# A change to a kernel

A Trainium2 kernel in raw Bass. Each change is traced through the code before it is run; then its result is given, and at the end why.

## The inputs

From the reference program:

~~~python
D_MODEL = 2048
BATCH = 1
SEQ = 512
DEPTH = 1
DEC_BATCH = 8
DEC_SEQ = 4
PAST_LEN = 1024
PAGE_SIZE = 128
N_HEADS = 8
HEAD_DIM = 128
ATTN_WIDTH = N_HEADS * HEAD_DIM
ROT_DIM = HEAD_DIM // 4
ROPE_THETA = 500000.0
IDX_HEADS = 16
IDX_DIM = 64
IDX_ROT_DIM = IDX_DIM // 4
TOPK_MAX = 256
Q_BLOCK = 128
POOL_WINDOWS = (2, 4, 8, 16)
N_POOL_GROUPS = len(POOL_WINDOWS)
POOL_WIDTH = D_MODEL - ATTN_WIDTH
POOL_GROUP_DIM = POOL_WIDTH // N_POOL_GROUPS
POOL_STATE = max(POOL_WINDOWS) - 1
MIX_WIDTH = ATTN_WIDTH + POOL_WIDTH
IN_SPLITS = (ATTN_WIDTH, ATTN_WIDTH, ATTN_WIDTH, ATTN_WIDTH,
             IDX_HEADS * IDX_DIM, IDX_DIM, IDX_HEADS, POOL_WIDTH, POOL_WIDTH)
IN_COLS = sum(IN_SPLITS)
DEEPNORM_ALPHA = (2 * DEPTH) ** 0.25
DEEPNORM_BETA = (8 * DEPTH) ** -0.25
LN_EPS = 1e-5
kernel_name = 'hybrid_dsa_pool_decode_step'
_drawn_inputs = setup_inputs
def setup_inputs(seed: int = 0) -> dict:
    key = jax.random.key(seed)
    ks = jax.random.split(key, 13)
    n_pages = PAST_LEN // PAGE_SIZE
    n_pool = (DEC_BATCH * n_pages * 5) // 4
    f32 = jnp.float32
    x_prompt = jax.random.normal(ks[0], (BATCH, SEQ, D_MODEL), f32)
    x_sample = jax.random.normal(ks[1], (DEC_BATCH, DEC_SEQ, D_MODEL), f32)
    cache_k = jax.random.normal(ks[2], (DEPTH, n_pool, PAGE_SIZE, N_HEADS, HEAD_DIM), f32)
    cache_v = jax.random.normal(ks[3], (DEPTH, n_pool, PAGE_SIZE, N_HEADS, HEAD_DIM), f32)
    cache_kidx = jax.random.normal(ks[4], (DEPTH, n_pool, PAGE_SIZE, IDX_DIM), f32)
    state_pool = jax.random.normal(ks[5], (DEPTH, DEC_BATCH, POOL_STATE, POOL_WIDTH), f32)
    page_table = jax.random.permutation(ks[6], n_pool)[:DEC_BATCH * n_pages].reshape(DEC_BATCH, n_pages).astype(jnp.int32)
    col_scale = np.ones((IN_COLS,), np.float32)
    col_scale[2 * ATTN_WIDTH:3 * ATTN_WIDTH] = DEEPNORM_BETA
    w_in = jax.random.normal(ks[7], (DEPTH, D_MODEL, IN_COLS), f32) * (D_MODEL ** -0.5) * jnp.asarray(col_scale)
    w_pool = jax.random.normal(ks[8], (DEPTH, N_POOL_GROUPS, POOL_GROUP_DIM, POOL_GROUP_DIM), f32) * (POOL_GROUP_DIM ** -0.5)
    pool_scale = 1.0 + 0.1 * jax.random.normal(ks[9], (DEPTH, POOL_WIDTH), f32)
    w_out = jax.random.normal(ks[10], (DEPTH, MIX_WIDTH, D_MODEL), f32) * (MIX_WIDTH ** -0.5) * DEEPNORM_BETA
    ln_g = 1.0 + 0.02 * jax.random.normal(ks[11], (DEPTH, D_MODEL), f32)
    ln_b = 0.02 * jax.random.normal(ks[12], (DEPTH, D_MODEL), f32)
    return {'x_prompt': x_prompt, 'x_sample': x_sample, 'cache_k': cache_k, 'cache_v': cache_v,
            'cache_kidx': cache_kidx, 'state_pool': state_pool, 'page_table': page_table,
            'w_in': w_in, 'w_pool': w_pool, 'pool_scale': pool_scale, 'w_out': w_out,
            'ln_g': ln_g, 'ln_b': ln_b}
def setup_inputs(seed=0):
    import zlib
    import numpy as np
    out = dict(_drawn_inputs(seed))
    spreads = {}
    factors = {'cache_k': 3.447,
     'cache_v': 2.674,
     'cache_kidx': 3.067,
     'pool_scale': 3.187,
     'ln_g': 2.904,
     'ln_b': 2.906}
    for name, (base, spread) in spreads.items():
        noise = np.random.default_rng([zlib.crc32(name.encode()), seed]).standard_normal(out[name].shape)
        drawn = base * np.exp(spread * noise) if base else spread * noise
        out[name] = __import__('jax').numpy.asarray(drawn.astype(out[name].dtype))
    for name, factor in factors.items():
        out[name] = (out[name] * factor).astype(out[name].dtype)
    return out
~~~

## The kernel

This version passes the check below. Parts that the changes do not touch are left out, as marked.

~~~python
from contextlib import ExitStack
import concourse.bass as bass
from concourse import mybir
ALU = mybir.AluOpType
ACT = mybir.ActivationFunctionType
AX = mybir.AxisListType
F32 = mybir.dt.float32
F32R = mybir.dt.float32r
BF16 = mybir.dt.bfloat16
I32 = mybir.dt.int32
P = 128
D = 2048
# ... lines 13 to 15 left out
NT = 4
NS = NB * NT
T = NP_ + NS
HT = T // 2
TT = NP_ // P
H = 8
IH = 16
ID = 64
PAGES = 8
PAST = PAGES * P
L = PAST + NS
TOPK_P = 128
TOPK_S = 256
ROUND = 8
GROUPS = 4
WINDOWS = (2, 4, 8, 16)
# ... lines 32 to 37 stand in the diff
EPS = 1e-5
MASKED = -1e30
PICKED = -3e38
Q0, K0, V0, GA0, QI0, KI0, U0, GB0 = 0, 1024, 2048, 3072, 4096, 5120, 5200, 6224
KW = 80
HU = KC // 2
TRI = [0, 128, 384, 768, 1280]
# ... lines 45 to 50 left out
class Turn:
    def __init__(self, slot, before):
        self.slot, self.full, self.free, self.read = slot, before + 1, before + 1, before + 2
# ... lines 54 to 56 left out
class Banks:
    def __init__(self, banks):
        self.used = dict.fromkeys(banks, 0)
    def stage(self, names, banks, times=1):
        assert times == 1 or len(names) % len(banks) == 0, len(names)
        step = len(names) // len(banks)
        table = {name: (banks[k % len(banks)], self.used[banks[k % len(banks)]] + k // len(banks))
                 for k, name in enumerate(names)}
        assert len(table) == len(names)
        for k in range(len(names)):
            self.used[banks[k % len(banks)]] += times if times == 1 else 0
        for b in banks if times > 1 else ():
            self.used[b] += times * step
        def at(name, i=None, ago=0):
            b, n = table[name]
            return Turn(b, n if i is None else i * step + (n - ago * step))
        return at
class Steps:
    def __init__(self, eng, sem):
        self.eng, self.sem, self.done, self.i, self.per = eng, sem, 0, None, 0
    def value(self):
        return self.done if self.i is None else self.i * self.per + self.done
    def step(self, ins):
        ins.then_inc(self.sem, 1)
        self.done += 1
# ... lines 82 to 88 left out
def layer_program(nc, x_prompt, x_sample, cache_k, cache_v, cache_kidx, state_pool, page_table,
                  w_in, w_pool, pool_scale, w_out, ln_g, ln_b, square, idx_rot, head_rot, windows,
                  y_prompt, y_sample, p_k, p_v, p_kidx, p_pool, s_k, s_v, s_kidx, s_pool):
    ds = bass.ds
    ctx = ExitStack()
    with ctx:
        def sem(name):
            return ctx.enter_context(nc.semaphore(name))
        def sems(name, n):
            return [sem(f"{name}{j}") for j in range(n)]
        def sb(name, shape, dt=F32, where=ctx):
            return where.enter_context(nc.sbuf_tensor(name, shape, dt))
# ... lines 101 to 108 left out
        qS = sb("qS", [P, H, NS])
        kS = sb("kS", [P, H, NS])
        vS = sb("vS", [NS, H, P])
        gateS = sb("gateS", [P, H, NS])
        sq = sb("sq", [P, 288])
        ident, causal, newmask = sq[:, 0:P], sq[:, P:2 * P], sq[0:NS, 256:288]
        pageT = sb("pageT", [1, NB * PAGES], I32)
        halfscale = sb("halfscale", [P, H])
        stat = sb("stat", [P, 32])
        outer = ExitStack()
        scoreS = sb("scoreS", [NS, L], F32, outer)
# ... lines 120 to 127 left out
        with ExitStack() as s:
# ... lines 129 to 133 left out
            kiPage = sb("kiPage", [P, NB * PAGES, ID], F32, s)
            kiPT = sb("kiPT", [P, 2, 4, P], F32, s)
            scoreST = sb("scoreST", [P, PAGES, NS], F32, s)
            scoreSTn = sb("scoreSTn", [NS, NS], F32, s)
            qiS = sb("qiS", [P, 2, IH, NS], F32, s)
            qiN = sb("qiN", [P, H, NS], F32, s)
            kiN = sb("kiN", [P, 5, ID], F32, s)
        with ExitStack() as s:
            qT = sb("qT", [P, 2, T], F32, s)
            kT = sb("kT", [P, 2, T], F32, s)
            vN = sb("vN", [P, 2, TT, P], F32, s)
            kN = sb("kN", [P, 5, P], F32, s)
            gate = sb("gate", [P, 2, T], F32, s)
            tanhC = sb("tanhC", [P, T], F32, s)
            prob = sb("prob", [P, TRI[4]], F32, s)
# ... lines 149 to 158 stand in the diff
            win = sb("win", [P, 2, UW], F32, s)
            pooledS = sb("pooledS", [P, 2, NS], F32, s)
            wp = sb("wp", [P, 2, 256], F32, s)
            hist = sb("hist", [NB * HIST, 2, P], F32, s)
            uN = hist[0:NS]
# ... lines 164 to 170 stand in the diff
            mv = sb("mv", [P, 5, 2], F32, s)
            std = sb("std", [P, 5], F32, s)
        flat = mixed[:].rearrange("p k t -> p (k t)")
        gbc, bbc = flat[:, 0:D], flat[:, D:2 * D]
        acc = [ctx.enter_context(nc.psum_tensor(f"acc{j}", [P, 2, 512], F32)) for j in range(2)]
        four = (4, 5, 6, 7)
        bank = {j: ctx.enter_context(nc.psum_tensor(f"bank{j}", [P, 512], F32)) for j in four}
        dropD = nc.dram_tensor("dropD", [NS, L], F32, kind="Internal").ap()
# ... lines 179 to 186 left out
        bank_free = {j: sem(f"bank_free{j}") for j in four}
# ... lines 188 to 204 left out
        drop_ready = sem("drop_ready")
# ... lines 206 to 209 left out
        dve_steps = sem("dve_steps")
# ... lines 211 to 213 left out
        drop_out = sem("drop_out")
        mask_in = sems("mask_in", 2)
        pad_ready = sem("pad_ready")
        k_in = sems("k_in", 2)
        v_in = sems("v_in", 4)
        v_free = sems("v_free", 4)
# ... lines 220 to 225 stand in the diff
        pooled_ready = sem("pooled_ready")
        un_sent = sem("un_sent")
        mix_high = sem("mix_high")
        mix_low = sem("mix_low")
# ... lines 230 to 240 left out
        banks = Banks(four)
        xb = banks.stage([f"x{t}{q}" for t in range(TT + 1) for q in range(4)], four)
        ab = banks.stage(["wi"], four)
        def rt(place):
            return [f"{place}{e}{t}" for e in range(2) for t in (1, 2, 3)]
        rb = banks.stage([*rt("r0"), *rt("r1")], four, 4)
        zb = banks.stage(["T0", "T1", "ki", "kis", *rt("z"), *(u for n in range(NB) for u in (f"R{n}", f"T{n + 2}")
                                                               if u not in ("T8", "T9"))], four)
        nb = banks.stage(["Rn", "S0", "S1", "Sn"], four)
        def c_uses(X):
            return [f"{u}{X}" for u in ("P0", "P1", "O0", "P2", "O1", "P3", "O2", "O3")]
        cb = banks.stage(["v0", "vs0", "v1", "vs1", "k0", "ks0", "S00", "S10", "S20", "S30", "k1", "ks1",
# ... lines 253 to 262 stand in the diff
            return bank[b.slot]
        def stand_alone(eng):
            eng.sem_inc(apart, 1)
        block = ctx.enter_context(nc.Block())
# ... lines 267 to 269 left out
        def _(sp):
            def load_unit(view, half, col, t, width=P):
                sp.wait_ge(stage_ready[t.slot], t.free)
                stand_alone(sp)
                sp.dma_start(rawW[:, t.slot, :, 0:width],
                             view[:, half * HU:(half + 1) * HU, ds(col, width)]).then_inc(w_landed[t.slot], 16)
# ... lines 276 to 283 left out
            sp.dma_start(s_pool[0, :, 0:HIST - NT, :], state_pool[0, :, NT:HIST, :]).then_inc(spool_sent, 16)
# ... lines 285 to 288 left out
            def load_page(cache, dst, page, done):
                sp.dma_start(dst, cache[ds(page, 1)].rearrange("a p n -> p (a n)")).then_inc(done, 16)
# ... lines 291 to 294 left out
            with sp.Fori(0, 4) as i:
                for j in range(2):
                    load_tile(w_view, QI0 + (2 * i + j) * P, TILE_A + j, i, 2)
                    for q in range(4):
                        b = xb(f"x{TT}{q}")
                        sp.wait_ge(bank_free[b.slot], b.read)
# ... lines 301 to 327 left out
            sp.wait_ge(bank_free[b.slot], b.read)
# ... lines 329 to 333 left out
            def group(g, last):
                def pool_loads():
                    b = bb("m1s", g, ago=1)
                    sp.wait_ge(bank_full[b.slot], b.full)
                    stand_alone(sp)
                    sp.wait_ge(un_sent, 64 * g + 32)
                    for j in range(2):
                        sp.dma_start(hist[:, j, :], state_pool[0].rearrange("b r c -> (b r) c")[:, ds((2 * g + j) * P, P)]
                                     ).then_inc(hist_in[j], 16)
                    sp.dma_start(wp[:], w_pool[0, ds(g, 1)].rearrange("g (c p) d -> p (g c) d", p=P)).then_inc(wp_in, 16)
                def mask(X):
# ... lines 345 to 353 stand in the diff
                    sp.wait_ge(v_free[t.slot], t.free)
                    load_page(cv, vPage[:, t.slot, :, :].rearrange("p h d -> p (h d)"), page, v_in[t.slot])
                def unit(j):
                    tile, half = 2 + j // 2, j % 2
# ... lines 358 to 392 left out
            for name in ("m1p", "m1s"):
                b = bb(name, GROUPS - 1)
                sp.wait_ge(bank_free[b.slot], b.read)
            sp.wait_ge(un_sent, 32 * (2 * GROUPS + 1))
# ... lines 397 to 415 left out
            sp.wait_ge(kn_sent, 32 * (H + 1))
            sp.wait_ge(vn_sent[0], 32 * (H // 2 + 1))
            sp.wait_ge(vn_sent[1], 32 * (H // 2 + 1))
            sp.wait_ge(un_sent, 32 * (2 * GROUPS + 1))
        @block.gpsimd
        def _(pool):
# ... lines 422 to 433 left out
            pool.tensor_tensor(y[:, 1, :], y[:, 1, :], gbc, ALU.mult).then_inc(pool_steps, 1)
            pool.wait_ge(pool_steps, 1)
            pool.tensor_tensor(y[:, 1, :], y[:, 1, :], bbc, ALU.add).then_inc(y_ready[1], 1)
            pool.wait_ge(y_scaled, 1)
            pool.tensor_tensor(y[:, 3, :], y[:, 3, :], bbc, ALU.add).then_inc(y_ready[3], 1)
        @block.scalar
        def _(act):
            def high(tile, half, i=None, per=0, width=P):
# ... lines 442 to 447 left out
                act.activation(wH[:, t.slot, :, 0:width], rawW[:, t.slot, :, 0:width],
                               ACT.Copy).then_inc(high_ready[t.slot], 1)
# ... lines 450 to 455 left out
            def out_of(b, dst, src):
                act.activation(dst, src, ACT.Copy).then_inc(bank_free[b.slot], 1)
# ... lines 458 to 463 left out
            for t in range(TT + 1):
# ... lines 465 to 468 left out
                for q in range(4):
                    b = xb(f"x{t}{q}")
                    src = bank_wait(act, b)[:, 0:4 * n]
                    act.activation(actH[:, 4 * q:4 * q + 4, t * P:t * P + n],
                                   src.rearrange("p (k t) -> p k t", k=4), ACT.Copy).then_inc(x_high, 1)
            for q in range(4):
                b = xb(f"x{TT}{q}")
                act.wait_ge(bank_free[b.slot], b.read)
# ... lines 477 to 481 left out
            act.activation(halves(kiT[0:ID, :]), src[0:ID], ACT.Copy).then_inc(copied, 1)
# ... lines 483 to 533 left out
            with act.Fori(0, 4) as i:
                def values(X):
# ... lines 536 to 540 left out
                    out_of(b2, vS[:, ds(2 * i + X, 1), :].rearrange("p a d -> p (a d)"), bank_wait(act, b2)[0:NS, 0:P])
                    act.wait_ge(bank_free[b.slot], b.read)
                    act.dma_start(p_v[0, 0, :, ds(2 * i + X, 1), :].rearrange("(t p) a d -> p t (a d)", p=P),
                                  vN[:, X, :, :]).then_inc(vn_sent[X], 16)
                    act.wait_ge(bank_free[b2.slot], b2.read)
                    act.dma_start(s_v[0, :, :, ds(2 * i + X, 1), :].rearrange("b t a d -> (b t) (a d)"),
                                  vS[:, ds(2 * i + X, 1), :].rearrange("p a d -> p (a d)")).then_inc(vn_sent[X], 16)
                def keys(X):
                    b, b2 = cb(f"k{X}", i), cb(f"ks{X}", i)
                    src = bank_wait(act, b)
                    act.wait_ge(kn_sent, 64 * i + 32 * X + 32)
                    out_of(b, kN[:, 0:TT, :].rearrange("p t d -> p (t d)"), src[:])
                    out_of(b2, kN[0:NS, TT, :], bank_wait(act, b2)[0:NS, 0:P])
                def keys_out(X):
                    b, b2 = cb(f"k{X}", i), cb(f"ks{X}", i)
                    act.wait_ge(bank_free[b.slot], b.read)
                    act.dma_start(p_k[0, 0, :, ds(2 * i + X, 1), :].rearrange("(t p) a d -> p t (a d)", p=P),
                                  kN[:, 0:TT, :]).then_inc(kn_sent, 16)
                    act.wait_ge(bank_free[b2.slot], b2.read)
# ... lines 560 to 563 left out
                def exps(X):
                    for t in range(TT):
                        b = cb(f"S{t}{X}", i)
                        act.wait_ge(bank_free[b.slot], b.read)
                        pr = prob[:, TRI[t]:TRI[t + 1]]
                        act.activation(pr, pr, ACT.Exp, bias=stat[:, t:t + 1], scale=-1.0,
                                       accum_out=stat[:, 8 + t:9 + t]).then_inc(exp_ready, 1)
                def probs_turned(X, tiles):
                    for t in tiles:
                        b = cb(f"P{t}{X}", i)
                        src = bank_wait(act, b)
                        if t >= 2:
                            bank_wait(act, cb(f"O{t - 2}{X}", i))
                        out_of(b, probT[:, t % 2, 0:t + 1, :].rearrange("p s t -> p (s t)"), src[:, 0:(t + 1) * P])
                for j in range(8):
# ... lines 579 to 606 left out
                    act.activation(halves(dst), src, ACT.Copy).then_inc(copied, 1)
# ... lines 608 to 615 left out
            for t in range(TT):
                b = cb(f"O{t}1", 3)
                act.wait_ge(bank_free[b.slot], b.read)
            act.wait_ge(kn_sent, 32 * (H + 1))
            for X in range(2):
                act.wait_ge(vn_sent[X], 32 * (H // 2 + 1))
            act.activation(stat[:, 30:31], halfscale[:, 0:1], ACT.Copy).then_inc(c_done, 1)
            act.wait_ge(drop_ready, 1)
            act.dma_start(dropD, scoreS[:]).then_inc(drop_out, 16)
            with act.Fori(0, GROUPS) as g:
                def keys_copied(X, lo, hi):
                    for n in range(lo, hi, 2):
                        b = bb(f"K{n}{'ab'[X]}", g)
                        out_of(b, kPT[:, 1, :, :].rearrange("p h k -> p (h k)"), bank_wait(act, b)[:])
                def sample_view(ap, lo, hi):
                    return ap[:, HIST + NP_:UW].rearrange("p (b r) -> p b r", b=NB)[:, :, lo:hi]
                def history(t):
                    b = bb(f"h{t}", g)
                    src = bank_wait(act, b)[:, 0:NB * HIST].rearrange("p (b r) -> p b r", b=NB)
                    act.wait_ge(pooled_ready, 2 * g + t + 1)
                    out_of(b, sample_view(U[:, t], 0, HIST), src)
                def copy_tile(t):
                    src, copied = projected(TILE_B + t, g, 4)
                    if t < 2:
                        if t == 0:
                            bank_wait(act, bb("m1s", g, ago=1))
# ... lines 642 to 644 left out
                        act.activation(sample_view(U[:, t], HIST, UE),
                                       src[:, 1, NP_ - HT:HT].rearrange("p (b r) -> p b r", b=NB),
                                       ACT.Copy).then_inc(copied, 1)
                    else:
                        if t == 3:
                            act.wait_ge(gate_ready, H + 2 * g + 1)
                        act.activation(halves(rot[:]), src, ACT.Tanh, scale=0.5)
                        act.activation(halves(raw[:, t - 2]), src, ACT.Copy).then_inc(copied, 1)
                def last_rows(t):
                    b = bb(f"u{t}", g)
                    src = bank_wait(act, b)
                    act.wait_ge(un_sent, 64 * g + 32 * t + 32)
                    act.activation(uN[0:HIST, 0, :], src[0:HIST, 0:P], ACT.Copy)
                    out_of(b, uN[:, 1, :], src[0:NS, P:2 * P])
                    act.wait_ge(bank_free[b.slot], b.read)
                    col = ds((2 * g + t) * P, P)
                    act.dma_start(p_pool[0, 0, :, col], uN[0:HIST, 0, :]).then_inc(un_sent, 16)
                    act.dma_start(s_pool[0, :, HIST - NT:HIST, col], uN[:, 1, :]).then_inc(un_sent, 16)
                for X in range(2):
# ... lines 664 to 666 left out
                    else:
                        last_rows(1)
                    high(TILE_B + 2 * X + 2, 0, g, 4)
                    keys_copied(X, 9, 13)
                    if X == 0:
# ... lines 672 to 692 stand in the diff
                b = bb(name, GROUPS - 1)
                act.wait_ge(bank_free[b.slot], b.read)
            b = bb("OTb", GROUPS - 1)
            act.wait_ge(bank_free[b.slot], b.read)
            for k in range(KC):
                act.activation(actH[:, k, :], mixed[:, k, :], ACT.Copy).then_inc(mix_high, 1)
            with act.Fori(0, 7) as i:
                for j in range(2):
                    high(TILE_D + j + 2, 0, i, 2)
                    src, copied = projected(TILE_D + j, i, 2)
                    act.activation(halves(raw[:, j]), src, ACT.Copy).then_inc(copied, 1)
                    high(TILE_D + j + 2, 1, i, 2)
            for j in range(2):
                src, copied = projected(TILE_D + 14 + j)
                act.activation(halves(raw[:, j]), src, ACT.Copy).then_inc(copied, 1)
# ... lines 708 to 710 left out
            for t in range(TT + 1):
                n = P if t < TT else NS
                act.activation(y[0:n, t, :], y[0:n, t, :], ACT.Identity, bias=stat[0:n, 8 + t:9 + t],
                               scale=stat[0:n, t:t + 1]).then_inc(norm_ready, 1)
        @block.tensor
        def _(pe):
# ... lines 717 to 723 left out
            def unit(tile, half, i=None, per=0, width=P, quarters=(0, 1), chunk_ready=None):
                t, u = turn(tile, 2, i, per), turn(2 * tile + half, 4, i, 2 * per)
                if 0 in quarters:
                    pe.wait_ge(stage_ready[u.slot], u.read)
# ... lines 728 to 742 left out
            def take(b):
                pe.wait_ge(bank_free[b.slot], b.free)
                return bank[b.slot]
            def full(b, last):
                last.then_inc(bank_full[b.slot], 1)
            def copied(tile, i=None, per=0):
                t = turn(tile, 2, i, per)
                pe.wait_ge(acc_copied[t.slot], t.read)
# ... lines 751 to 765 left out
            for q in range(4):
                b = xb(f"x{TT}{q}")
                pe.wait_ge(bank_free[b.slot], b.read)
# ... lines 769 to 791 left out
            def pages_turned(n):
                b = zb(f"T{n}")
                dst = take(b)
                for a in range(PAGES // 2):
                    at = n * PAGES + 2 * a
                    last = pe.transpose(dst[:, a * P:(a + 1) * P], kiPage[:, at:at + 2, :].rearrange("p a d -> p (a d)"), ident)
                full(b, last)
            pe.wait_ge(kip_in, 16 * NB * PAGES)
# ... lines 800 to 808 left out
            pe.wait_ge(qi_ready, H + 1)
# ... lines 810 to 812 left out
            for n in range(NB):
                b, b2 = zb(f"T{n}"), zb(f"R{n}")
                dst = take(b2)
                pe.wait_ge(bank_free[b.slot], b.read)
# ... lines 817 to 826 left out
            pe.wait_ge(bank_free[b.slot], b.read)
# ... lines 828 to 835 left out
            with pe.Fori(0, 4) as i:
# ... lines 837 to 856 left out
                def values_of(X, t):
                    bv, bp, b = cb(f"v{X}", i), cb(f"P{t}{X}", i), cb(f"O{t}{X}", i)
                    dst = take(b)
                    pe.wait_ge(bank_free[bv.slot], bv.read)
                    pe.wait_ge(bank_free[bp.slot], bp.read)
# ... lines 862 to 900 left out
            with pe.Fori(0, GROUPS) as g:
                def quarter(X, n):
                    unit(TILE_B + 2 * X + n // 4, n // 2 % 2, g, 4, quarters=(n % 2,))
                def key_pages(X, beside):
                    def turned(n):
                        pair, hp = n // 4, n % 4
# ... lines 907 to 909 left out
                        b = bb(f"K{n}{'ab'[X]}", g)
                        dst = take(b)
                        for e in range(2):
                            for a in range(2):
                                last = pe.transpose(dst[:, (2 * e + a) * P:(2 * e + a + 1) * P],
                                                    kPage[:, 1 - k.slot, a, 2 * hp + e, :], ident)
                        full(b, last)
                    def products(n):
                        pair, hp = n // 4, n % 4
                        b, st = bb(f"K{n}{'ab'[X]}", g), b67(f"S{pair // 2}{'ab'[X]}", g)
                        pe.wait_ge(bank_free[b.slot], b.read)
                        if n == 0:
                            pe.wait_ge(pad_ready, 2 * g + X + 1)
                        if n % 8 == 0:
# ... lines 924 to 932 stand in the diff
                    for n in range(16):
                        if n + 1 < 16:
                            turned(n + 1)
                        beside(n)
                        products(n)
                def new_keys(X):
# ... lines 939 to 985 stand in the diff
                    dst = take(b)
                    pe.wait_ge(hist_in[t], 16 * g + 16)
                    full(b, pe.transpose(dst[:, 0:NB * HIST], hist[:, t, :], ident[0:NB * HIST, 0:NB * HIST]))
                def last_rows(t):
                    b = bb(f"u{t}", g)
                    dst = take(b)
                    copied(TILE_B + t, g, 4)
                    pe.transpose(dst[0:HIST, 0:P], U[:, t, NP_:NP_ + HIST], ident)
                    full(b, pe.transpose(dst[0:NS, P:2 * P], newU[:, t, :], ident))
# ... lines 995 to 1049 left out
        def _(dve):
            own = Steps(dve, dve_steps)
            n = 0
            for t in range(TT + 1):
                m = P if t < TT else NS
                for q in range(4):
# ... lines 1056 to 1058 left out
                    at = (slice(None), slice(4 * q, 4 * q + 4), slice(t * P, t * P + m))
                    dve.tensor_tensor(actL[at], bank[b.slot][:, 0:4 * m].rearrange("p (k t) -> p k t", k=4),
                                      actH[at].bitcast(F32), ALU.subtract).then_inc(bank_free[b.slot], 1)
# ... lines 1062 to 1070 left out
            def copied(tile, i=None, per=0):
                t = turn(tile, 2, i, per)
                dve.wait_ge(acc_copied[t.slot], t.read)
# ... lines 1074 to 1082 left out
            dve.tensor_copy(wiN[:, :, 2:2 + IH], bank_wait(dve, b)[:, 0:3 * IH].rearrange("p (t h) -> p t h", t=3)
                            ).then_inc(bank_free[b.slot], 1)
            dve.wait_ge(bank_free[b.slot], b.read)
            own.wait()
            def add_head(b, before, t, r, h):
                sc = scoreP[:, TRI[t] - P:TRI[t + 1] - P]
                dve.wait_ge(relu_full[r.slot], r.full)
                dve.wait_ge(bank_free[before.slot], before.read)
# ... lines 1091 to 1106 left out
            dve.wait_ge(qi_ready, H + 1)
# ... lines 1108 to 1113 left out
            for b in behind[-3:]:
                dve.wait_ge(bank_free[b.slot], b.read)
            for t in (1, 2, 3):
                at = TRI[t + 1] - 2 * P
# ... lines 1118 to 1147 left out
            dve.tensor_reduce(scoreSTn[:], v.rearrange("p h t -> p t h"), AX.X, ALU.add).then_inc(bank_free[b.slot], 1)
            for half in range(2):
                b = nb(f"S{half}")
                dve.tensor_copy(scoreS[:, 512 * half:512 * (half + 1)], bank_wait(dve, b)[0:NS, :]
                                ).then_inc(bank_free[b.slot], 1)
            b = nb("Sn")
            dve.tensor_tensor(scoreS[:, PAST:L], bank_wait(dve, b)[0:NS, 0:NS], newmask, ALU.add
                              ).then_inc(bank_free[b.slot], 1)
            dve.wait_ge(bank_free[b.slot], b.read)
# ... lines 1157 to 1173 left out
            with dve.Fori(0, 4) as i:
# ... lines 1175 to 1178 left out
                def softmax(X):
                    for t in range(TT):
                        b = cb(f"S{t}{X}", i)
                        src = bank_wait(dve, b)
                        stand_alone(dve)
                        dve.tensor_tensor_reduce(prob[:, TRI[t]:TRI[t + 1]], src[:, 0:(t + 1) * P],
                                                 keepP[:, TRI[t]:TRI[t + 1]], -SCALE, 3e38, ALU.add, ALU.min,
                                                 stat[:, t:t + 1]).then_inc(bank_free[b.slot], 1)
                    for t in range(TT):
# ... lines 1188 to 1191 left out
                        dve.tensor_scalar(pr, pr, stat[:, 16 + t:17 + t], None, ALU.mult).then_inc(prob_ready, 1)
                def gated(X, tiles):
                    for t in tiles:
                        b = cb(f"O{t}{X}", i)
                        cols = slice(t * P, (t + 1) * P)
                        dve.scalar_tensor_tensor(mixed[:, ds(2 * i + X, 1), cols].rearrange("p a t -> p (a t)"),
                                                 bank_wait(dve, b)[:, 0:P], 0.5, gate[:, X, cols],
                                                 ALU.mult, ALU.mult).then_inc(bank_free[b.slot], 1)
# ... lines 1200 to 1223 left out
                gated(1, range(TT))
                own.leave(4)
            own.wait()
            dve.tensor_scalar(scoreS[:], scoreS[:], PICKED / 1.5, MASKED, ALU.is_gt, ALU.mult).then_inc(drop_ready, 1)
# ... lines 1228 to 1258 stand in the diff
                    dve.wait_ge(wtab_in, 16)
                    u, src = U[:, t, :], U[:, t, :]
                    for lv in range(4):
                        lo, w = (2 << lv) - 1, 1 << lv
                        dst = win[:, lv % 2, :]
                        own.step(dve.scalar_tensor_tensor(dst[:, lo:UW], src[:, lo - w:UW - w], wtab[:, ds(g * WT + lv, 1)],
                                                          src[:, lo:UW], ALU.mult, ALU.add))
                        own.wait()
                        src = dst
                    inv = wtab[:, ds(g * WT + 4, 1)]
                    samples = lambda ap: ap[:, HIST + NP_:UW].rearrange("p (b r) -> p b r", b=NB)[:, :, HIST:UE]
                    dve.scalar_tensor_tensor(pooledS[:, t, :].rearrange("p (b r) -> p b r", b=NB),
                                             samples(src), inv, samples(u), ALU.mult, ALU.subtract)
                    b = bb(f"u{t}", g)
                    dve.wait_ge(bank_full[b.slot], b.full)
                    dve.scalar_tensor_tensor(u[:, 2 * HIST:HIST + NP_], src[:, 2 * HIST:HIST + NP_], inv,
                                             u[:, 2 * HIST:HIST + NP_], ALU.mult, ALU.subtract)
                    first = win[:, 0, HIST:2 * HIST]
                    own.step(dve.tensor_tensor(first, src[:, HIST:2 * HIST], wtab[:, ds(g * WT + 5, HIST)], ALU.mult))
# ... lines 1278 to 1280 left out
                def make_gate(t):
                    copied(TILE_B + 2 + t, g, 4)
                    dve.scalar_tensor_tensor(raw[:, t, :], rot[:], 1.0, raw[:, t, :], ALU.add, ALU.mult
                                             ).then_inc(gate_ready, 1)
                for X in range(2):
                    queries(X)
                    keys_copied(X)
                    softmax(X)
                    pool_inputs(X)
                    if X == 1:
# ... lines 1291 to 1297 stand in the diff
                dve.wait_ge(gate_ready, 2 * g + H + 2)
                for e in range(2):
                    for part, cols in (("p", slice(0, NP_)), ("s", slice(NP_, T))):
                        b = bb(f"m{e}{part}", g)
                        dve.scalar_tensor_tensor(mixed[:, ds(H + 2 * g + e, 1), cols].rearrange("p a t -> p (a t)"),
                                                 bank_wait(dve, b)[:, 0:cols.stop - cols.start],
                                                 halfscale[:, ds(2 * g + e, 1)], raw[:, e, cols],
                                                 ALU.mult, ALU.mult).then_inc(bank_free[b.slot], 1)
                own.leave(GROUPS)
# ... lines 1307 to 1311 left out
            def residual(d, j, i):
                b = yb(f"yp{j}", i)
                at = y[:, 0:TT, ds(d * P, P)]
                dve.scalar_tensor_tensor(at, at, ALPHA, bank_wait(dve, b)[:].rearrange("p (t c) -> p t c", t=TT),
                                         ALU.mult, ALU.add).then_inc(bank_free[b.slot], 1)
                b = yb(f"ys{j}", i)
                at = y[0:NS, TT, ds(d * P, P)]
                dve.scalar_tensor_tensor(at, at, ALPHA, bank_wait(dve, b)[0:NS, 0:P], ALU.mult, ALU.add
                                         ).then_inc(bank_free[b.slot], 1)
                dve.wait_ge(bank_free[b.slot], b.read)
# ... lines 1322 to 1337 left out
            dve.tensor_scalar(mv[:, :, 1], mv[:, :, 1], EPS, None, ALU.add).then_inc(var_ready, 1)
# ... lines 1339 to 1344 left out
            for t in (0, 2, 3, 4):
# ... lines 1346 to 1353 left out
                dve.tensor_tensor(y[0:m, t, :], y[0:m, t, :], bbc[0:m], ALU.add).then_inc(y_ready[t], 1)
def rotation(dim, rotated, rows):
    import numpy as np
    half = rotated // 2
# ... lines 1358 to 1405 left out
~~~

## The check

Each version is built for the chip and then run in the instruction-level simulator with its race detector on. The run must end, and the outputs must be finite and agree with the reference within bounds. A version can fail by a data race, a semaphore race, a deadlock, NaN or inf, wrong values, a read of memory that it has not written, or a refusal by the build. The simulator fills memory that was never written with NaN and refuses most reads of bytes that still belong to an earlier tile.

## Change 1, to the kernel above

~~~diff
--- before.py
+++ after.py
@@ -32,6 +32,8 @@
 HIST = 15
 UE = HIST + NT
 UW = HIST + NP_ + NB * UE
+QUARTERS, SPAN = 4, P // 4
+HALF = H // QUARTERS
 SCALE = 128.0 ** -0.5
 ISCALE = 1.0 / 32.0
 ALPHA = 2.0 ** 0.25
@@ -149,10 +151,10 @@
             probT = sb("probT", [P, 2, TT, P], F32, s)
         outer.close()
         with ExitStack() as s:
-            probS = sb("probS", [NS, L], F32, s)
+            probS = sb("probS", [P, L], F32, s)
             vPage = sb("vPage", [P, 4, H, P], F32, s)
             kPT = sb("kPT", [P, 2, 2, 2 * P], F32, s)
-            qPad = sb("qPad", [P, 2, H * (NS + NT)], F32, s)
+            qPad = sb("qPad", [P, 2, HALF * (P + NT)], F32, s)
             probST = sb("probST", [P, PAGES, NS], F32, s)
             probSTn = sb("probSTn", [NS, NS], F32, s)
             U = sb("U", [P, 2, UW], F32, s)
@@ -164,7 +166,7 @@
             newU = sb("newU", [P, 2, NS], F32, s)
             wtab = sb("wtab", [P, GROUPS * WT], F32, s)
             kPage = sb("kPage", [P, 2, 2, H, P], F32, s)
-            outS = probS[0:NT, 0:H * P].rearrange("p (h d) -> p h d", h=H)
+            outS = probS[:, 0:HALF * P].rearrange("p (a d) -> p a d", a=HALF)
         with ExitStack() as s:
             y = sb("y", [P, 5, D], F32, s)
             bn = sb("bn", [P, 5, KC, 6], F32, s)
@@ -220,6 +222,7 @@
         max_ready = sem("max_ready")
         exps_ready = sem("exps_ready")
         probS_ready = sem("probS_ready")
+        probS_clear = sem("probS_clear")
         hist_in = sems("hist_in", 2)
         wtab_in = sem("wtab_in")
         wp_in = sem("wp_in")
@@ -253,10 +256,12 @@
                           *c_uses(0), "S01", "S11", "S21", "S31", *c_uses(1)], four, 4)
         def key_uses(X, lo, hi):
             return [f"K{n}{X}" for n in range(lo, hi)]
+        def probs_uses(X):
+            return [f"Pt{n}{X}" for n in range(3)]
         bb = banks.stage([*key_uses("a", 0, 9), "h0", *key_uses("a", 9, 13), "h1", *key_uses("a", 13, 16), "Sna", "u0",
-                          "Pta", "OTa", *key_uses("b", 0, 9), "u1", *key_uses("b", 9, 16), "Snb", "Ptb", "OTb",
-                          "m0p", "m0s", "m1p", "m1s"], (4, 5), GROUPS)
-        b67 = banks.stage([f"{w}{half}{X}" for X in "ab" for w in "SO" for half in range(2)], (6, 7), GROUPS)
+                          *probs_uses("a"), "OTa", *key_uses("b", 0, 9), "u1", *key_uses("b", 9, 16), "Snb",
+                          *probs_uses("b"), "OTb", "m0p", "m0s", "m1p", "m1s"], (4, 5), GROUPS)
+        b67 = banks.stage([f"{w}{X}" for X in "ab" for w in ("S0", "S1", "O")], (6, 7), GROUPS)
         yb = banks.stage(["yp0", "ys0", "yp1", "ys1"], four, 8)
         def bank_wait(eng, b):
             eng.wait_ge(bank_full[b.slot], b.full)
@@ -345,9 +350,12 @@
                     b = bb("OTa", g) if X else bb("OTb", g, ago=1)
                     sp.wait_ge(bank_full[b.slot], b.full)
                     sp.wait_ge(drop_out, 16)
-                    stand_alone(sp)
-                    sp.dma_start(probS[:], dropD[ds((2 * g + X) * NT, NT), :].unsqueeze(0).to_broadcast([H, NT, L])
-                                 ).then_inc(mask_in[X], 16)
+                    sp.wait_ge(probS_clear, 1)
+                    for j in range(QUARTERS):
+                        stand_alone(sp)
+                        sp.dma_start(probS[SPAN * j:SPAN * j + HALF * NT, :],
+                                     dropD[ds((2 * g + X) * NT, NT), :].unsqueeze(0).to_broadcast([HALF, NT, L])
+                                     ).then_inc(mask_in[X], 16)
                 def value_page(X, p):
                     t = turn(8 * X + p, 4, g, 16)
                     page = page_number(cv, (2 * g + X) * PAGES + p)
@@ -672,21 +680,24 @@
                         history(1)
                     keys_copied(X, 13, 16)
                     act.wait_ge(max_ready, 2 * g + X + 1)
-                    act.activation(probS[:], probS[:], ACT.Exp, bias=stat[0:NS, 20:21], scale=-1.0,
-                                   accum_out=stat[0:NS, 21:22]).then_inc(exps_ready, 1)
+                    act.activation(probS[:], probS[:], ACT.Exp, bias=stat[:, 20:21], scale=-1.0,
+                                   accum_out=stat[:, 21:22]).then_inc(exps_ready, 1)
                     copy_tile(2 * X)
                     high(TILE_B + 2 * X + 2, 1, g, 4)
                     if X == 0:
                         last_rows(0)
-                    b = bb(f"Pt{'ab'[X]}", g)
-                    src = bank_wait(act, b)
-                    act.activation(probST[:].rearrange("p a t -> p (a t)"), src[:, 0:PAGES * NS], ACT.Copy)
-                    out_of(b, probSTn[:], src[0:NS, PAGES * NS:(PAGES + 1) * NS])
+                    for n in range(3):
+                        b = bb(f"Pt{n}{'ab'[X]}", g)
+                        src = bank_wait(act, b)
+                        if n < 2:
+                            out_of(b, probST[:, 4 * n:4 * n + 4, :].rearrange("p a (j r) -> p (a j) r", j=QUARTERS),
+                                   src[:].rearrange("p (a r) -> p a r", r=SPAN)[:, :, 0:HALF * NT])
+                        else:
+                            out_of(b, probSTn[:].rearrange("p (j r) -> p j r", j=QUARTERS),
+                                   src[0:NS, 0:P].rearrange("p (j r) -> p j r", j=QUARTERS)[:, :, 0:HALF * NT])
                     high(TILE_B + 2 * X + 3, 0, g, 4)
-                    for half in range(2):
-                        b = b67(f"O{half}{'ab'[X]}", g)
-                        out_of(b, outS[:, 4 * half:4 * half + 4, :].rearrange("p h d -> p (h d)"),
-                               bank_wait(act, b)[0:NT, :])
+                    b = b67(f"O{'ab'[X]}", g)
+                    out_of(b, outS.rearrange("p a d -> p (a d)"), bank_wait(act, b)[:, 0:HALF * P])
                     copy_tile(2 * X + 1)
                     high(TILE_B + 2 * X + 3, 1, g, 4)
             for name in ("m1p", "m1s"):
@@ -924,9 +935,10 @@
                             take(st)
                         for e in range(2):
                             h = 2 * hp + e
-                            last = pe.matmul(bank[st.slot][0:NS, pair % 2 * 256:pair % 2 * 256 + 256],
+                            at = h % QUARTERS * SPAN
+                            last = pe.matmul(bank[st.slot][at:at + SPAN, pair % 2 * 256:pair % 2 * 256 + 256],
                                              qPad[:, X, h * NS:(h + 1) * NS], kPT[:, n % 2, e, :],
-                                             start=(h == 0), stop=(h == H - 1))
+                                             start=(h < QUARTERS), stop=(h >= QUARTERS))
                         if n % 8 == 7:
                             full(st, last)
                     turned(0)
@@ -939,47 +951,56 @@
                     b = bb(f"Sn{'ab'[X]}", g)
                     dst = take(b)
                     for h in range(H):
-                        last = pe.matmul(dst[0:NS, 0:NS], qPad[:, X, h * NS:(h + 1) * NS], kS[:, h, :],
-                                         start=(h == 0), stop=(h == H - 1))
+                        at = h % QUARTERS * SPAN
+                        last = pe.matmul(dst[at:at + SPAN, 0:NS], qPad[:, X, h * NS:(h + 1) * NS], kS[:, h, :],
+                                         start=(h < QUARTERS), stop=(h >= QUARTERS))
                     full(b, last)
                 def probs_turned(X):
-                    b = bb(f"Pt{'ab'[X]}", g)
-                    dst = take(b)
-                    pe.wait_ge(probS_ready, 2 * g + X + 1)
-                    stand_alone(pe)
-                    for p in range(PAGES):
-                        pe.transpose(dst[:, p * NS:(p + 1) * NS], probS[:, p * P:(p + 1) * P], ident[0:NS, 0:NS])
-                    full(b, pe.transpose(dst[0:NS, PAGES * NS:(PAGES + 1) * NS], probS[:, PAST:L], ident[0:NS, 0:NS]))
+                    for n in range(3):
+                        b = bb(f"Pt{n}{'ab'[X]}", g)
+                        dst = take(b)
+                        if n == 0:
+                            pe.wait_ge(probS_ready, 2 * g + X + 1)
+                            stand_alone(pe)
+                        if n < 2:
+                            for p in range(4):
+                                last = pe.transpose(dst[:, p * P:(p + 1) * P],
+                                                    probS[:, (4 * n + p) * P:(4 * n + p + 1) * P], ident)
+                        else:
+                            last = pe.transpose(dst[0:NS, 0:P], probS[:, PAST:L], ident)
+                        full(b, last)
                 def value_pages(X, lo, hi):
-                    outs = [b67(f"O{half}{'ab'[X]}", g) for half in range(2)]
+                    o = b67(f"O{'ab'[X]}", g)
                     def products(h, probs, values, start, stop):
-                        return pe.matmul(bank[outs[h // 4].slot][0:NT, h % 4 * P:(h % 4 + 1) * P], probs, values,
-                                         start=start and h % 4 == 0, stop=stop and h % 4 == 3, skip_group_check=True)
+                        a, j = h // QUARTERS, h % QUARTERS
+                        return pe.matmul(bank[o.slot][j * SPAN:j * SPAN + NT, a * P:(a + 1) * P], probs, values,
+                                         start=start and a == 0, stop=stop and a == HALF - 1, skip_group_check=True)
+                    def column(h):
+                        a, j = h // QUARTERS, h % QUARTERS
+                        return slice((j * HALF + a) * NT, (j * HALF + a + 1) * NT)
                     if lo == 0:
-                        for b in outs:
-                            take(b)
-                        bp = bb(f"Pt{'ab'[X]}", g)
-                        pe.wait_ge(bank_free[bp.slot], bp.read)
+                        take(o)
+                        for n in (1, 2):
+                            bp = bb(f"Pt{n}{'ab'[X]}", g)
+                            pe.wait_ge(bank_free[bp.slot], bp.read)
                     for p in range(lo, hi):
                         v = turn(8 * X + p, 4, g, 16)
                         pe.wait_ge(v_in[v.slot], 16 * v.full)
                         for h in range(H):
-                            last = products(h, probST[:, p, h * NT:(h + 1) * NT], vPage[:, v.slot, h, :], p == 0, False)
+                            last = products(h, probST[:, p, column(h)], vPage[:, v.slot, h, :], p == 0, False)
                         last.then_inc(v_free[v.slot], 1)
                     if hi == PAGES:
                         for h in range(H):
-                            last = products(h, probSTn[:, h * NT:(h + 1) * NT], vS[:, h, :], False, True)
-                            if h % 4 == 3:
-                                full(outs[h // 4], last)
+                            last = products(h, probSTn[:, column(h)], vS[:, h, :], False, True)
+                        full(o, last)
                 def output_turned(X):
                     b = bb(f"OT{'ab'[X]}", g)
                     dst = take(b)
-                    for half in range(2):
-                        o = b67(f"O{half}{'ab'[X]}", g)
-                        pe.wait_ge(bank_free[o.slot], o.read)
+                    o = b67(f"O{'ab'[X]}", g)
+                    pe.wait_ge(bank_free[o.slot], o.read)
                     stand_alone(pe)
-                    for h in range(H):
-                        last = pe.transpose(dst[:, h * NT:(h + 1) * NT], outS[:, h, :], ident[0:NT, 0:NT])
+                    for a in range(HALF):
+                        last = pe.transpose(dst[:, a * P:(a + 1) * P], outS[:, a, :], ident)
                     full(b, last)
                 def history(t):
                     b = bb(f"h{t}", g)
@@ -1228,31 +1249,34 @@
             dve.wait_ge(c_done, 1)
             own.step(dve.memset(U[:, :, 0:HIST], 0.0))
             own.step(dve.memset(qPad[:], 0.0))
+            dve.memset(probS[:], 0.0).then_inc(probS_clear, 1)
             own.wait()
             with dve.Fori(0, GROUPS) as g:
                 own.enter(g, 2 * 6)
                 def queries(X):
-                    dve.tensor_copy(qPad[:, X, :].rearrange("p (h c) -> p h c", h=H)[:, :, 0:NT],
-                                    qS[:, :, ds((2 * g + X) * NT, NT)]).then_inc(pad_ready, 1)
+                    dve.tensor_copy(qPad[:, X, :].rearrange("p (a c) -> p a c", a=HALF)[:, :, 0:P]
+                                    .rearrange("p a (j r) -> p a j r", j=QUARTERS)[:, :, :, 0:NT],
+                                    qS[:, :, ds((2 * g + X) * NT, NT)].rearrange("p (a j) t -> p a j t", a=HALF)
+                                    ).then_inc(pad_ready, 1)
                 def keys_copied(X):
                     for n in range(0, 16, 2):
                         b = bb(f"K{n}{'ab'[X]}", g)
                         dve.tensor_copy(kPT[:, 0, :, :].rearrange("p h k -> p (h k)"), bank_wait(dve, b)[:]
                                         ).then_inc(bank_free[b.slot], 1)
                 def softmax(X):
-                    dve.wait_ge(mask_in[X], 16 * g + 16)
+                    dve.wait_ge(mask_in[X], 16 * QUARTERS * (g + 1))
                     parts = ((b67(f"S0{'ab'[X]}", g), 0, 512), (b67(f"S1{'ab'[X]}", g), 512, PAST), (bb(f"Sn{'ab'[X]}", g), PAST, L))
                     for n, (b, lo, hi) in enumerate(parts):
                         src = bank_wait(dve, b)
                         stand_alone(dve)
-                        dve.tensor_tensor_reduce(probS[:, lo:hi], src[0:NS, 0:hi - lo], probS[:, lo:hi], -SCALE, 3e38,
-                                                 ALU.add, ALU.min, stat[0:NS, 16 + n:17 + n]).then_inc(bank_free[b.slot], 1)
+                        dve.tensor_tensor_reduce(probS[:, lo:hi], src[:, 0:hi - lo], probS[:, lo:hi], -SCALE, 3e38,
+                                                 ALU.add, ALU.min, stat[:, 16 + n:17 + n]).then_inc(bank_free[b.slot], 1)
                     dve.wait_ge(bank_free[b.slot], b.read)
-                    dve.tensor_reduce(stat[0:NS, 20:21], stat[0:NS, 16:19], AX.X, ALU.min).then_inc(max_ready, 1)
+                    dve.tensor_reduce(stat[:, 20:21], stat[:, 16:19], AX.X, ALU.min).then_inc(max_ready, 1)
                     dve.wait_ge(exps_ready, 2 * g + X + 1)
-                    own.step(dve.reciprocal(stat[0:NS, 22:23], stat[0:NS, 21:22]))
+                    own.step(dve.reciprocal(stat[:, 22:23], stat[:, 21:22]))
                     own.wait()
-                    dve.tensor_scalar(probS[:], probS[:], stat[0:NS, 22:23], None, ALU.mult
+                    dve.tensor_scalar(probS[:], probS[:], stat[:, 22:23], None, ALU.mult
                                       ).then_inc(probS_ready, 1)
                 def pool_inputs(t):
                     copied(TILE_B + t, g, 4)
@@ -1291,7 +1315,7 @@
                         make_gate(0)
                     b = bb(f"OT{'ab'[X]}", g)
                     dve.scalar_tensor_tensor(mixed[:, 0:H, ds(NP_ + (2 * g + X) * NT, NT)],
-                                             bank_wait(dve, b)[:, 0:NS].rearrange("p (h t) -> p h t", h=H), 0.5,
+                                             bank_wait(dve, b)[:, 0:HALF * P].rearrange("p (h r) -> p h r", r=SPAN)[:, :, 0:NT], 0.5,
                                              gateS[:, :, ds((2 * g + X) * NT, NT)], ALU.mult, ALU.mult
                                              ).then_inc(bank_free[b.slot], 1)
                 make_gate(1)
~~~

### Trace

**Step 1. The hunks in order.**
- Constants: QUARTERS=4, SPAN=32, HALF=2.
- Allocation: probS goes from [32,1056] to [128,1056], qPad to 2×132 columns per X, and outS becomes a view of probS[:,0:256].
- Semaphore `probS_clear` is new.
- Banks: stage `bb` gets Pt0..Pt2 per X, and `b67` gets S0, S1, O per X.
- SP: `mask` waits `probS_clear` and issues four DMAs of 8 rows each.
- ACT: Exp on 128 rows, three Pt copies into probST/probSTn, one O copy into outS.
- - PE: score products write quadrants, new keys likewise, nine transposes in three bank turns, value products go to one bank, two output transposes.
- DVE: a new memset of probS, a new qPad layout, 128-row softmax, a target of 64(g+1) on mask_in, and a strided read of OT.

**Step 2. Query layout.** `queries` puts head h=4a+j at column 132a+32j+t. The stationary slice is 32h:32h+32. For h=0 this holds columns 0..31 with the head at 0..3. For h=4 it holds 128..159 with the head at 132..135, so local rows 4..7. For h=7 it is 224..255 with the head at 228..231, again local 4..7. Each product therefore lands in quadrant j, row 4a+t. The largest column used is 255 of 264, and the rest is zero from `memset(qPad[:], 0.0)`.

**Step 3. Are the accumulation flags right per quadrant?** `start=(h < QUARTERS)` issues one start in each of four quadrants, and h=4..7 add to them. The Trainium skill's PSUM page says that a first matmul clears bits per bank and written quadrant, so h=1 does not disturb h=0's quadrant. Pair 1 starts again in columns 256:512, which clears bits but not the data of finished pair 0. The sums hold. Output starts of 0, 32, 64 and 96 are legal column tiles.

**Step 4. Bank turns.** In `bb`, the old list had 16+16 K names, h0, h1, u0, u1, Sna, Snb, Pta, Ptb, OTa, OTb and four m names: 46. The new one has four more, 50, even over two banks. `b67` has 6 names: S0a→6, S1a→7, Oa→6, S0b→7, S1b→6, Ob→7. PE, ACT and DVE each look names up in the table. Waiting for Pt1 and Pt2 covers both banks: Pt0 and Pt2 share a bank, and Pt2's take follows Pt0's free. K, h, u and Sn names stay in the order they had.

**Step 5. Probabilities turned.** Pt0 and Pt1 hold four pages of 128 columns each. The copy takes `[:, :, 0:HALF * NT]` of 16 groups of 32, giving 16×8=128 values, which matches probST[:,4n:4n+4,:] as (4·4) by 8. probST column is 8j+4a+t, and `column(h)` gives (2j+a)·4, the same. Pt2 reads 32 rows by 128 columns, into 4×8. These agree.

**Step 6. Does outS carry unwritten PSUM rows?** The O products write rows 32j..32j+3, while ACT reads all 128 rows, columns 0:256. Oa uses bank 6 after S0a, and Ob bank 7 after S0b. Both score stages wrote all four quadrants over 512 columns. The other rows hold finite scores or zeros, and a start clears bits, not data. The transposes then put head (a,j) at 128a+32j+t, and DVE's view with r=32 reads exactly these.

**Step 7. Do spare probS rows stay finite?** Rows 8..31 of each quadrant start at 0 with zero scores. Exp gives 1, the sum is 1056, and the row becomes 1/1056. The next turn starts from that value, or from zeros in columns 0:256 after outS. Everything stays bounded. Rows 0..7 are rewritten by the mask DMAs.

**Step 8. Mask DMAs.** Each trip adds 4·16=64 to mask_in[X]. The targets are 64, 128 up to 256. The next use of the same semaphore comes after a later OT bank is full, which is past this softmax. The source rows 2·4 match 8 destination rows, ordered (a,t), as Step 2 needs. No stray count remains here.

**Step 9. Who else owns the bytes that the new memset writes?** `scoreS = sb("scoreS", [NS, L], F32, outer)` is the first tensor of `outer`, directly after `stat`. `outer.close()` comes before the last-phase scope, whose first tensor is `probS = sb("probS", [P, L], F32, s)`. The inner scopes opened above scoreS have ended as well. Both take 1056·4=4224 bytes per partition. With scoped allocation that reuses released space, probS begins where scoreS began, and its partitions 0..31 are scoreS itself.

**Step 10. Is scoreS still needed at the memset?** DVE issues `tensor_scalar(scoreS[:], ...).then_inc(drop_ready, 1)`. ACT increments `c_done`, then does `act.wait_ge(drop_ready, 1)` and `act.dma_start(dropD, scoreS[:]).then_inc(drop_out, 16)`. So the DMA starts reading scoreS after `drop_ready`. DVE's next lines are `dve.wait_ge(c_done, 1)`, memset U, memset qPad, then `dve.memset(probS[:], 0.0)`. The hunk prints every line between them. The ACT instruction that raises c_done stands before the DMA in ACT's program, so c_done says nothing about the DMA's completion.

**Step 11. Could something else order the DMA before the memset?** Only `drop_out` reports it, and its printed waiter is SP in `mask`: `sp.wait_ge(drop_out, 16)`. That orders the mask DMAs, which used to be the first writers of probS. The added `probS_clear` wait orders SP after the memset, but not the memset after drop_out. The U and qPad memsets only take time. The memset and the DMA read of partitions 0..31 are unordered on every schedule. If the zeros arrive first, dropD loses its -1e30 entries and the masks vanish, leaving finite wrong outputs.

**Step 12. Weighing.** The forecast is a data race between the DVE memset of probS and ACT's DMA out of scoreS, met before the first group trip and ahead of any effect on values. The layouts, bank turns and flags traced above hold. The remaining doubt is the allocator's placement, which the scopes strongly suggest, since probS follows `outer.close()` immediately.

Verdict before the run: it fails with a data race (chance of passing: 8 in 100).

### Result

The version failed with a data race.

~~~text
RaceCondition: Single-core race (core 0)
WRITE(probS) without proper synchronization with prior op WRITE(scoreS) which is DVE instruction #545, but this WRITE is only synchronized with DVE instructions through #544.
Prior Instruction I-6750 : DVE TensorScalarPtr wait:S[dve_steps]>=294 out=[dt.float32@scoreS_set:[[1056, 32], [1, 1056]]] in=[dt.float32@scoreS_set:[[1056, 32], [1, 1056]], -200000000000000000000000000000000000000, -1000000000000000000000000000000] op0=AluOpType.is_gt reverse0=False op1=AluOpType.mult reverse1=False apply_transpose=False is_tensor_scalar_addr=False is_scalar_tensor_tensor=False is_tensor_tensor_scan=False negate_second_output=False  update:S[drop_ready]++1
Current Instruction I-6754 : DVE Memset out=[dt.float32@probS_set:[[1056, 128], [1, 1056]]] mode=Const constant=0  update:S[probS_clear]++1
~~~

## Trying a fix

Steps 9 to 11 found it: probS reuses scoreS's bytes. The message pairs the memset I-6754 with DVE instruction #545, I-6750, which raises drop_ready, rather than the DMA; synchronization reaches only #544. Waiting for drop_out at 16 orders both behind it.

~~~diff
--- before.py
+++ after.py
@@ -1250,4 +1250,5 @@
             own.step(dve.memset(U[:, :, 0:HIST], 0.0))
             own.step(dve.memset(qPad[:], 0.0))
+            dve.wait_ge(drop_out, 16)
             dve.memset(probS[:], 0.0).then_inc(probS_clear, 1)
             own.wait()
~~~

ACT issues the DMA only after drop_ready, so its completion covers both the DVE write of scoreS and the DMA's read. No cycle arises: DVE raises drop_ready before the new wait, and ACT has already raised c_done. No count or size changes. The remaining risk is a hidden fault behind this early stop, chiefly ACT reading all 128 rows of the O bank when the value products write four rows per quadrant. Chance of passing: 80 in 100.

The patched version passed the check.

The pass confirms that waiting for `drop_out` removes the reported race and that nothing else in the change fails this check; the patched version was not run on a chip. The patch cures the fault and keeps the whole change. It gives up any overlap of the `probS` memset, and of DVE's work after it, with the DMA out of `scoreS`. The risk the forecast named, ACT reading all 128 rows of the O bank, did not show.

## Why change 1 failed

The deciding rule is that the first writer of reused memory must itself be ordered after the last write and the last read of the old tensor. `c_done` gives neither here. Before the change the first printed writers of `probS` were the mask DMAs, protected by `sp.wait_ge(drop_out, 16)`.

That DVE program order alone is not enough comes from the message. For the reported pair, the Trainium skill's VectorE page has a pipeline flush after every DVE op, yet denies that this makes a read after write safe; harm from two writes with two memsets between them is doubtful. The DMA pair would likely harm a chip: the DMA page says that only the full semaphore count shows a transfer is done.

The trace in hindsight. The forecast of a data race was right, and Steps 9 to 11 decided it. The missing wait they name is the real one, but the pair reported first is another.

Step 12 is false in naming the first fault: "between the DVE memset of probS and ACT's DMA out of scoreS". The message reports the memset against DVE's own `tensor_scalar`, which Step 10 quotes without asking whether one DVE write is ordered after another.

Step 9's placement rested on scoped allocation and left-out lines; the message settles it. Its name for the scope of `probS`, "last-phase", is false, since the printed code opens one more scope after it, for `y`; the placement does not turn on that. The patched version's pass supports Steps 2 to 8 on layout, banks and counts. The DMA race itself was not run to a report.

To carry over. When a change adds a write to a buffer placed over a released one, check that this write is ordered after the last write and the last read of the old buffer, DMA reads included. A wait on another queue that guarded the former first writer does not by itself cover the new one, and in this checker neither does program order on DVE.
